# Replacing the Strassen form of the w_bs product with plain row products, with the merge, operand splits and weight-remainder paths rearranged around it

A Trainium2 kernel in Tile, reviewed for correctness before it was run.

## The reference

~~~python
import math
import jax, jax.numpy as jnp
from jax import lax
import numpy as np
D_MODEL = 1024
BATCH = 1
SEQ = 1024
DEPTH = 1
PLE_DIM = 256
NORM_EPS = 1e-6
S5_WIDTH = 512
S5_GROUP = 16
S5_GROUPS = S5_WIDTH // S5_GROUP
S5_STATE = 64
S5_DT_MIN = 1e-3
S5_DT_MAX = 1e-1
LRU_WIDTH = 1280
LRU_HEADS = 10
LRU_HEAD_DIM = LRU_WIDTH // LRU_HEADS
LRU_C = 8.0
CONV_WIDTH = 4
IN_SPLITS = (
    S5_WIDTH,
    2 * S5_WIDTH,
    2 * S5_WIDTH + LRU_WIDTH,
    2 * S5_WIDTH + 2 * LRU_WIDTH,
    2 * S5_WIDTH + 2 * LRU_WIDTH + D_MODEL,
)
IN_COLS = 2 * S5_WIDTH + 2 * LRU_WIDTH + 2 * D_MODEL
kernel_name = 'hybrid_s5_rglru_gated_parallel'
def rms_norm(x, g):
    xf = x.astype(jnp.float32)
    y = xf * lax.rsqrt(jnp.mean(xf * xf, axis=-1, keepdims=True) + NORM_EPS)
    return (y * g.astype(jnp.float32)).astype(x.dtype)
def _linear_combine(e1, e2):
    a1, b1 = e1
    a2, b2 = e2
    return (a1 * a2, a2 * b1 + b2)
def s5_ssm(u, a_re, a_im, log_dt, b_re, b_im, c_re, c_im, d_skip):
    f32 = jnp.float32
    bsz, seqlen, _ = u.shape
    uf = u.astype(f32)
    ug = uf.reshape(bsz, seqlen, S5_GROUPS, S5_GROUP)
    lam = lax.complex(a_re.astype(f32), a_im.astype(f32))
    dt = jnp.exp(log_dt.astype(f32))[:, None]
    a_bar = jnp.exp(lam * dt)
    zoh = (a_bar - 1.0) / lam
    b = lax.complex(b_re.astype(f32), b_im.astype(f32))
    b_bar = zoh[..., None] * b
    bu = lax.complex(jnp.einsum('blgc,gnc->lbgn', ug, jnp.real(b_bar)),
                     jnp.einsum('blgc,gnc->lbgn', ug, jnp.imag(b_bar)))
    a_seq = jnp.broadcast_to(a_bar[None, None], (seqlen, 1, S5_GROUPS, S5_STATE))
    _, states = lax.associative_scan(_linear_combine, (a_seq, bu), axis=0)
    y = (jnp.einsum('lbgn,gcn->blgc', jnp.real(states), c_re.astype(f32))
         - jnp.einsum('lbgn,gcn->blgc', jnp.imag(states), c_im.astype(f32)))
    y = y.reshape(bsz, seqlen, S5_WIDTH) + d_skip.astype(f32) * uf
    return y.astype(u.dtype)
def causal_depthwise_conv(x, w, b):
    y = lax.conv_general_dilated(
        x, w[:, None, :].astype(x.dtype), window_strides=(1,),
        padding=[(CONV_WIDTH - 1, 0)],
        dimension_numbers=('NWC', 'WIO', 'NWC'),
        feature_group_count=x.shape[-1])
    return y + b
def rg_lru(x, w_a, b_a, w_x, b_x, lam):
    f32 = jnp.float32
    bsz, seqlen, _ = x.shape
    xf = x.astype(f32)
    xh = xf.reshape(bsz, seqlen, LRU_HEADS, LRU_HEAD_DIM)
    r = jax.nn.sigmoid(jnp.einsum('blhi,hij->blhj', xh, w_a.astype(f32)).reshape(bsz, seqlen, LRU_WIDTH)
                       + b_a.astype(f32))
    i = jax.nn.sigmoid(jnp.einsum('blhi,hij->blhj', xh, w_x.astype(f32)).reshape(bsz, seqlen, LRU_WIDTH)
                       + b_x.astype(f32))
    log_a = -LRU_C * r * jax.nn.softplus(-lam.astype(f32))
    a = jnp.exp(log_a)
    mult = jnp.sqrt(-jnp.expm1(2.0 * log_a))
    _, h = lax.associative_scan(_linear_combine, (a, mult * (i * xf)), axis=1)
    return h.astype(x.dtype)
def setup_inputs(seed: int = 0) -> dict:
    key = jax.random.key(seed)
    ks = jax.random.split(key, 32)
    f32 = jnp.float32
    def nrm(k, shape, scale):
        return jax.random.normal(k, shape, f32) * scale
    L, D, G, N, C, HD = DEPTH, D_MODEL, S5_GROUPS, S5_STATE, S5_GROUP, LRU_HEAD_DIM
    x = nrm(ks[0], (BATCH, SEQ, D), 1.0)
    p = nrm(ks[1], (DEPTH, BATCH, SEQ, PLE_DIM), 1.0)
    g_pre = 1.0 + nrm(ks[2], (L, D), 0.05)
    w_in = nrm(ks[3], (L, D, IN_COLS), D ** -0.5)
    s5_a_re = -0.5 + nrm(ks[4], (L, G, N), 0.01)
    s5_a_im = math.pi * jnp.arange(N, dtype=f32)[None, None, :] + nrm(ks[5], (L, G, N), 0.01)
    s5_log_dt = jax.random.uniform(ks[6], (L, G), f32, math.log(S5_DT_MIN), math.log(S5_DT_MAX))
    s5_b_re = nrm(ks[7], (L, G, N, C), C ** -0.5)
    s5_b_im = nrm(ks[8], (L, G, N, C), C ** -0.5)
    s5_c_re = nrm(ks[9], (L, G, C, N), N ** -0.5)
    s5_c_im = nrm(ks[10], (L, G, C, N), N ** -0.5)
    s5_d = nrm(ks[11], (L, S5_WIDTH), 1.0)
    w_glu = nrm(ks[12], (L, S5_WIDTH, 2 * S5_WIDTH), S5_WIDTH ** -0.5)
    w_bs = nrm(ks[13], (L, S5_WIDTH, D), S5_WIDTH ** -0.5)
    conv_w = nrm(ks[14], (L, CONV_WIDTH, LRU_WIDTH), CONV_WIDTH ** -0.5)
    conv_b = nrm(ks[15], (L, LRU_WIDTH), 0.01)
    lru_w_a = nrm(ks[16], (L, LRU_HEADS, HD, HD), HD ** -0.5)
    lru_b_a = nrm(ks[17], (L, LRU_WIDTH), 0.01)
    lru_w_x = nrm(ks[18], (L, LRU_HEADS, HD, HD), HD ** -0.5)
    lru_b_x = nrm(ks[19], (L, LRU_WIDTH), 0.01)
    a_c = jax.random.uniform(ks[20], (L, LRU_WIDTH), f32, 0.9, 0.999)
    sig = a_c ** (1.0 / LRU_C)
    lru_lambda = jnp.log(sig) - jnp.log1p(-sig)
    w_bl = nrm(ks[21], (L, LRU_WIDTH, D), LRU_WIDTH ** -0.5)
    w_out = nrm(ks[22], (L, D, D), D ** -0.5)
    g_post = 1.0 + nrm(ks[23], (L, D), 0.05)
    w_ple = nrm(ks[24], (L, PLE_DIM, D), PLE_DIM ** -0.5)
    w_ple_gate = nrm(ks[25], (L, D, D), D ** -0.5)
    return {
        'x': x, 'p': p, 'g_pre': g_pre, 'w_in': w_in,
        's5_a_re': s5_a_re, 's5_a_im': s5_a_im, 's5_log_dt': s5_log_dt,
        's5_b_re': s5_b_re, 's5_b_im': s5_b_im, 's5_c_re': s5_c_re, 's5_c_im': s5_c_im,
        's5_d': s5_d, 'w_glu': w_glu, 'w_bs': w_bs,
        'conv_w': conv_w, 'conv_b': conv_b,
        'lru_w_a': lru_w_a, 'lru_b_a': lru_b_a, 'lru_w_x': lru_w_x, 'lru_b_x': lru_b_x,
        'lru_lambda': lru_lambda, 'w_bl': w_bl, 'w_out': w_out, 'g_post': g_post,
        'w_ple': w_ple, 'w_ple_gate': w_ple_gate,
    }
def reference(x, p, g_pre, w_in, s5_a_re, s5_a_im, s5_log_dt, s5_b_re, s5_b_im,
              s5_c_re, s5_c_im, s5_d, w_glu, w_bs, conv_w, conv_b,
              lru_w_a, lru_b_a, lru_w_x, lru_b_x, lru_lambda, w_bl, w_out, g_post,
              w_ple, w_ple_gate):
    for i in range(DEPTH):
        h = rms_norm(x, g_pre[i])
        proj = h @ w_in[i]
        s5_x, s5_g, lru_x, lru_g, gate_s, gate_l = jnp.split(proj, IN_SPLITS, axis=-1)
        y_s = s5_ssm(s5_x, s5_a_re[i], s5_a_im[i], s5_log_dt[i], s5_b_re[i], s5_b_im[i],
                     s5_c_re[i], s5_c_im[i], s5_d[i])
        glu_a, glu_b = jnp.split(jax.nn.gelu(y_s) @ w_glu[i], 2, axis=-1)
        y_s = glu_a * jax.nn.sigmoid(glu_b) * jax.nn.silu(s5_g)
        z_s = y_s @ w_bs[i]
        c = causal_depthwise_conv(lru_x, conv_w[i], conv_b[i])
        y_l = rg_lru(c, lru_w_a[i], lru_b_a[i], lru_w_x[i], lru_b_x[i], lru_lambda[i])
        z_l = (y_l * jax.nn.silu(lru_g)) @ w_bl[i]
        merged = jax.nn.sigmoid(gate_s) * z_s + jax.nn.sigmoid(gate_l) * z_l
        x = x + rms_norm(merged @ w_out[i], g_post[i])
        x = x + (p[i] @ w_ple[i]) * jax.nn.sigmoid(x @ w_ple_gate[i])
    return x
_drawn_inputs = setup_inputs
def setup_inputs(seed=0):
    import zlib
    import numpy as np
    out = dict(_drawn_inputs(seed))
    spreads = {}
    factors = {'s5_a_re': 200.0,
     'lru_b_a': 40.976,
     'lru_b_x': 25.912,
     's5_a_im': 29.096,
     's5_log_dt': 31.104,
     's5_b_re': 40.144,
     's5_b_im': 40.672,
     's5_c_re': 40.568,
     's5_c_im': 39.968}
    for name, (base, spread) in spreads.items():
        noise = np.random.default_rng([zlib.crc32(name.encode()), seed]).standard_normal(out[name].shape)
        drawn = base * np.exp(spread * noise) if base else spread * noise
        out[name] = __import__('jax').numpy.asarray(drawn.astype(out[name].dtype))
    for name, factor in factors.items():
        out[name] = (out[name] * factor).astype(out[name].dtype)
    return out
~~~

## The kernel before

This version passed the check below.

Parts that the change does not touch are left out, as marked.

~~~python
import math
from contextlib import ExitStack
import concourse.bass as bass
import concourse.tile as tile
from concourse import mybir
from concourse._compat import with_exitstack
from concourse.masks import make_identity
F32 = mybir.dt.float32
F32R = mybir.dt.float32r
I32 = mybir.dt.int32
AF = mybir.ActivationFunctionType
ALU = mybir.AluOpType
PSUM = bass.MemoryType.PSUM
DRAM = bass.MemoryType.DRAM
P = 128
NT = 1024
HT = 512
ND = 8
NS = 4
NL = 10
EPS = 1e-6
MAGIC = 12582912.0
# ... lines 23 to 25 left out
TWO_PI = (6.28125, 0.0019340515136718750, 1.2552365660667419e-06, -4.6957524e-10)
CPAR = (("g_pre", 8), ("g_post", 8), ("lam", 10), ("b_a", 10), ("b_x", 10), ("conv_b", 10), ("conv_w", 40))
SPAR = (("a_re", 48), ("a_im", 48), ("log_dt", 48), ("d_skip", 32), ("b", 1024), ("c", 1024))
PARTS = ("A11", "S2", "A12", "S3", "S1", "A22", "S4")
def weight_plan():
    blocks, quads = [], []
    def chunk(names):
        first = len(blocks)
        blocks.extend(names)
        return (first, len(names))
    def cut(c):
        for o in range(0, c[1], 4):
            quads.append(("plain", c, o, min(4, c[1] - o)))
    def col(name, m, ks):
        return [(name, k, m) for k in ks]
    def plain(names):
        for o in range(0, len(names), 8):
            cut(chunk(names[o:o + 8]))
    def pairs(name, rows, nk, parts=PARTS):
        h = nk // 2
        lo, hi = range(h), range(h, nk)
        c0 = chunk([b for ks in (lo, hi) for r in rows for b in col(name, r[0], ks)])
        c1 = chunk([b for ks in (lo, hi) for r in rows for b in col(name, r[1], ks)])
        for part in parts:
            quads.append((part, c0, c1, 4))
    for m in range(0, ND, 2):
        plain(col("w_ple", m, range(2)) + col("w_ple", m + 1, range(2)))
    for m in range(0, NS, 2):
        for ks in (range(4), range(4, ND)):
            plain(col("w_in", m, ks) + col("w_in", m + 1, ks))
    for m in (*range(36, 44), *range(28, 36), 4, 5):
        plain(col("w_in", m, range(ND)))
    def gated(m, head):
        c = chunk(col("w_in", m, range(ND)))
        quads.append(("plain", c, 0, 4))
        if head >= 0:
            plain([("w_a", head, 0), ("w_x", head, 0)])
        quads.append(("plain", c, 4, 4))
    for m in range(NL):
        gated(8 + m, m - 1)
        plain(col("w_in", 18 + m, range(ND)))
    gated(6, NL - 1)
    plain(col("w_in", 7, range(ND)))
    for d in range(ND):
        if d == 3:
            for j in range(NS):
                plain(col("w_glu", 4 + j, range(NS)) + col("w_glu", j, range(NS)))
        if d == 0:
            for ks in (range(0, 4), range(4, 8), range(8, 10)):
                plain(col("w_bl", 0, ks) + col("w_bl", 1, ks))
        elif d > 1:
            for ks in (range(0, 8), range(8, 10)):
                plain(col("w_bl", d, ks))
    for d in range(0, ND, 4):
        pairs("w_bs", [(d, d + 1), (d + 2, d + 3)], NS)
    def outs(m, ks):
        cut(chunk(col("w_out", m, ks) + col("w_out", m + 2, ks)))
    lo, hi = range(4), range(4, 8)
    for m, ks in ((0, lo), (4, lo), (0, hi)):
        outs(m, ks)
    for m in range(0, ND, 2):
        c0, c1 = (chunk(col("w_out", m + i, range(ND))) for i in range(2))
        quads.extend((part, c0, c1, 4) for part in ("O2", "S3", "S1", "O4" if m else "S4"))
    for m, ks in ((1, hi), (5, hi), (4, hi)):
        outs(m, ks)
    cs = [chunk(col("w_ple_gate", m, range(ND))) for m in range(ND)]
    for h in range(2):
        if not h:
            for ks in (lo, hi):
                cut(chunk(col("w_ple_gate", 0, ks) + col("w_ple_gate", 1, ks)))
        for c in cs[0 if h else 2:]:
            cut(c)
    return blocks, quads
BLOCKS, QUADS = weight_plan()
FIRST = ("A11", "O2")
def chunk_users():
    last, begun = {}, {}
    for i, q in enumerate(QUADS):
        for c in q[1:2] if q[0] == "plain" else q[1:3]:
            if q[0] in FIRST or q[0] == "plain" and q[2] == 0:
                begun[c] = i
            last[begun[c], c] = i
    return last
LAST = chunk_users()
class Weights:
    RING = 6
    RAW = 4
    ON_CHIP = 8
    def __init__(self, ctx, tc, src):
        self.nc = tc.nc
        self.src = src
        self.rawp = ctx.enter_context(tc.tile_pool(name="wraw", bufs=self.RAW))
        self.tmp = ctx.enter_context(tc.tile_pool(name="wtmp", bufs=1))
        self.ring = ctx.enter_context(tc.tile_pool(name="wring", bufs=self.RING))
# ... lines 120 to 123 left out
        self.ready = []
        self.done = []
        self.owed = []
        self.sums = {}
        self.pos = 0
    def load(self, c):
        if c[1] == 2:
            t = self.tmp.tile([P, 2 * P], F32, tag="rawg", name=f"wraw{self.loads}")
        else:
            t = self.rawp.tile([P, 8 * P], F32, tag="raw", name=f"wraw{self.loads}")
        self.loads += 1
        self.nc.sync.dma_start(t[:, :c[1] * P], self.src[:, c[0] * P:(c[0] + c[1]) * P])
        return t
    def fetch(self, upto):
        while self.fetched <= min(upto, len(QUADS) - 1):
            q = QUADS[self.fetched]
            need = 2 if q[0] in FIRST else 1 if q[0] == "plain" and q[2] == 0 else 0
            small = need == 1 and q[1][1] == 2
            live = self.live[small] = [i for i in self.live[small] if i >= len(self.done) - len(self.owed)]
            if need + len(live) > (1 if small else self.RAW):
                return
            for c in q[1:1 + need]:
# ... lines 146 to 148 left out
    def sum(self, upto):
        G = self.nc.gpsimd
        while len(self.ready) <= min(upto, len(QUADS) - 1):
            i = len(self.ready)
            self.fetch(i)
            q = QUADS[i]
            s = self.sums
            if q[0] == "O2" and len(self.done) < i:
                return
            def add(name, a, b, op, into=None):
                if into is None:
                    s[name] = self.tmp.tile([P, HT], F32, tag=name, name=f"w{name}_{i}")
                else:
                    s[name] = s[into]
                G.tensor_tensor(s[name], s[a], s[b], op)
            if q[0] == "plain":
                _, c, o, n = q
                self.ready.append((self.raws[c][:, o * P:(o + n) * P], n))
                continue
            if q[0] in FIRST:
                r0, r1 = (self.raws[c] for c in q[1:3])
                s.update(A11=r0[:, :HT], A12=r0[:, HT:], A21=r1[:, :HT], A22=r1[:, HT:])
            if q[0] in ("S2", "O2"):
                self.lows(i)
                add("S1", "A21", "A22", ALU.add)
                add("S2", "S1", "A11", ALU.subtract)
            if q[0] in ("S4", "O4"):
                add("S4", "A12", "S2", ALU.subtract, "S2")
            if q[0] == "S3":
                add("S3", "A11", "A21", ALU.subtract, "A21")
            self.ready.append((s[q[0].replace("O", "S")], 4))
    def make(self, upto):
        nc = self.nc
        while len(self.done) <= min(upto, len(QUADS) - 1):
            i = len(self.done)
            self.sum(i)
            src, n = self.ready[i]
            t = self.ring.tile([P, 2, 4, P], F32R, tag="q", name=f"wq{i}")
            hi = t[:, 0].rearrange("p b m -> p (b m)")[:, :n * P]
            lo = t[:, 1].rearrange("p b m -> p (b m)")[:, :n * P]
            nc.scalar.activation(hi, src, AF.Copy)
            if i < self.ON_CHIP:
                self.owed.append((i, lo, src, hi))
            else:
                nc.scalar.activation(lo, src, AF.Copy, scale=-1.0)
                nc.gpsimd.dma_start(lo.bitcast(F32), src, accum_op=ALU.add)
            self.done.append(t)
    def lows(self, upto):
        while self.owed and self.owed[0][0] <= upto:
            _, lo, src, hi = self.owed.pop(0)
            self.nc.vector.tensor_tensor(lo, src, hi.bitcast(F32), ALU.subtract)
    def next(self):
        self.make(self.pos)
        self.lows(self.pos)
        t = self.done[self.pos]
        n = QUADS[self.pos][3]
        self.pos += 1
        return [(t[:, 0, b, :], t[:, 1, b, :]) for b in range(n)]
    def ahead(self, held=1):
        n = self.pos + self.RING - 1 - held
        self.make(n)
# ... lines 210 to 213 left out
def tile_hybrid_trunk(
    ctx: ExitStack,
    tc: tile.TileContext,
    x: bass.AP,
# ... lines 218 to 222 left out
):
    nc = tc.nc
    V, S, G, T = nc.vector, nc.scalar, nc.gpsimd, nc.tensor
    const = ctx.enter_context(tc.tile_pool(name="const", bufs=1))
    dram = ctx.enter_context(tc.tile_pool(name="dram", bufs=1, space=DRAM))
    px = ctx.enter_context(tc.tile_pool(name="px", bufs=2, space=PSUM))
    wide_ctx = ExitStack()
    pw2 = wide_ctx.enter_context(tc.tile_pool(name="pw2", bufs=3, space=PSUM))
    W = Weights(ctx, tc, w)
    pages = ctx.enter_context(tc.tile_pool(name="pages", bufs=1))
    page_pool = {i: pages for i in range(14)}
    def page(i, name, dt=F32R):
        return page_pool[i].tile([P, 2 * NT], dt, tag=f"pg{i}", name=name)
    ple_d = dram.tile([ND, P, NT], F32, name="ple_d")
    sgl_d = dram.tile([ND, P, NT], F32, name="sgl_d")
    sgs_d = dram.tile([ND, P, NT], F32, name="sgs_d")
    sil_d = dram.tile([NS, P, NT], F32, name="sil_d")
    ms_d = dram.tile([ND, P, NT], F32, name="ms_d")
    yl_d = dram.tile([P, NT], F32, name="yl_d")
    u_d = dram.tile([NS, 8, 16, 8, P], F32, name="u_d")
    y_d = dram.tile([NS, 8, 16, 8, P], F32, name="y_d")
    def cst(shape, name, value=None, dt=F32):
        t = const.tile(shape, dt, name=name)
# ... lines 246 to 262 left out
    HALF = [slice(0, HT), slice(HT, NT)]
    def split(hi, lo, src, eng=None):
        S.activation(hi, src, AF.Copy)
        (eng or V).tensor_tensor(lo, src, hi.bitcast(F32), ALU.subtract)
    def three(ps, wb, xb, start, stop, more=False):
        (wh, wl), (xh, xl) = wb, xb
        T.matmul(ps, wh, xh, start=start, stop=False, skip_group_check=more)
        T.matmul(ps, wh, xl, start=False, stop=False, skip_group_check=more)
        T.matmul(ps, wl, xh, start=False, stop=stop, skip_group_check=more)
    def bank(name):
        return pp.tile([P, HT], F32, tag="pp", name=name)
    def wide(name):
        return pw2.tile([P, NT], F32, tag="pw2", name=name)
    bg = []
    def tick():
        for g in list(bg):
            if next(g, bg) is bg:
                bg.remove(g)
    def drain():
        while bg:
            tick()
    def plain(nk, rhs, name, halves=(0, 1), wblocks=None):
        ps = {h: bank(f"ps_{name}_{h}") for h in halves}
        k = 0
        while k < nk:
# ... lines 288 to 293 left out
            if wblocks is None:
                tick()
        return ps
    def two(nk, rhs, name, pre=lambda k: None, ps=None):
        if ps is None:
            ps = [[bank(f"ps_{name}{t}_{h}") for h in range(2)] for t in range(2)]
        for k0 in range(0, nk, 4):
            wb = W.next()
            if k0 + 4 <= nk:
                wb += W.next()
            n = len(wb) // 2
            for k in range(k0, k0 + n):
                pre(k)
                if k % 2 == 0:
                    W.ahead(2)
                for t in range(2):
                    for h in range(2):
                        three(ps[t][h], wb[t * n + k - k0], rhs(k, h), k == 0, k == nk - 1)
                tick()
        return ps
    def rows(rhs, name, nk=ND, between=lambda q: False):
        ps = wide(f"ps_{name}")
        k, held = 0, 1
        while k < nk:
            W.ahead(held)
            for wb in W.next():
                for h in range(2):
                    three(ps[:, HALF[h]], wb, rhs(k, h), k == 0, k == nk - 1)
                k += 1
                if k % 2 == 0:
                    tick()
            held = 1 + bool(between(k // 4 - 1))
        return ps
    def strassen(ops, kh, npr, u2, name, dest, done, post=lambda: None):
        rng = range(npr)
        def run(op, banks, start):
            W.ahead()
            q = W.next()
            for i in rng:
                for k in range(kh):
                    three(banks[i], q[i * kh + k], ops[op](k), start and k == 0, k == kh - 1, not start)
            tick()
        def banks(n):
            return [bank(f"{name}{n}{i}") for i in rng]
        xs = banks("X")
        run("B11", xs, True)
        for i in rng:
            S.activation(u2[i], xs[i], AF.Copy)
        post()
        ys = banks("Y")
        run("T2", ys, True)
        for i in rng:
            V.tensor_tensor(u2[i], u2[i], ys[i], ALU.add)
        post()
        run("B21", xs, False)
        for i in rng:
            done(i, "11", xs[i])
        post()
        mid = [("T3", banks("Z"), "21", "T4"), ("T1", banks("W"), "12", "B22")]
        c22 = [dest(i, "22") for i in rng]
        for n, (op, bs, _, _) in enumerate(mid):
            run(op, bs, True)
            for i in rng:
                V.tensor_tensor(c22[i], c22[i] if n else u2[i], bs[i], ALU.add)
                if n:
                    done(i, "22", c22[i])
            post()
        for n, (_, bs, which, op) in enumerate(mid):
            run(op, bs, False)
            for i in rng:
                c = dest(i, which)
                c = u2[i] if n and c is None else c
                V.tensor_tensor(c, u2[i], bs[i], ALU.add)
                done(i, which, c)
            post()
    def build_ops(q, ops, lo_eng):
        q11, q12, q21, q22 = q
        split(*ops["B11"], q11, lo_eng())
        split(*ops["B22"], q22, lo_eng())
        yield
        V.tensor_tensor(q11, q12, q11, ALU.subtract)
        V.tensor_tensor(q12, q22, q12, ALU.subtract)
        V.tensor_tensor(q22, q22, q11, ALU.subtract)
        split(*ops["T2"], q22, lo_eng())
        yield
        split(*ops["B21"], q21, lo_eng())
        V.tensor_tensor(q21, q21, q22, ALU.subtract)
        split(*ops["T3"], q12, lo_eng())
        yield
        split(*ops["T1"], q11, lo_eng())
        split(*ops["T4"], q21, lo_eng())
        yield
    def tok_rstd(v, ssqs, n, name, res, diag):
        nch = n // P
        ps = px.tile([P, HT], F32, tag="px", name=f"pst_{name}")
        for c in range(nch):
            for j, ssq in enumerate(ssqs):
                T.matmul(ps[:, c:c + 1], ssq[:, c * P:(c + 1) * P], ones[:, 0:1], start=j == 0, stop=j == len(ssqs) - 1)
        yield
        v = v.rearrange("p (i n) -> p i n", i=4)
# ... lines 394 to 402 left out
        for h in range(n // HT):
            pb = px.tile([P, HT], F32, tag="px", name=f"psb_{name}_{h}")
# ... lines 405 to 408 left out
            for c in range(4):
                cc = 4 * h + c
                T.matmul(pb[:, c * P:(c + 1) * P], ones, diag[:, cc, :], start=True, stop=True)
            res.append(pb)
        yield
    def pexp(take, src, n):
        x0, kf, q, e, m1 = (take(n) for _ in range(5))
        si = take(n).bitcast(I32)
        V.tensor_scalar(x0, src, -87.3, 89.0, ALU.max, ALU.min)
        yield
        V.tensor_scalar(kf, x0, LOG2E, MAGIC, ALU.mult, ALU.add)
# ... lines 420 to 444 left out
    def weave(*gens):
        gens = list(gens)
        while gens:
# ... lines 448 to 450 left out
            yield
    def quarter(t):
        return t.rearrange("p (k n) -> p k n", n=HT)
    tc.swap_default_side()
    s5x = ExitStack()
    sk = s5x.enter_context(tc.tile_pool(name="sk", bufs=1))
    pctx = ExitStack()
    prob = pctx.enter_context(tc.tile_pool(name="prob", bufs=1))
    pro = pctx.enter_context(tc.tile_pool(name="pro", bufs=1))
    x_half = [pool.tile([P, 4, NT], F32, name=f"xt{i}") for i, pool in enumerate((pro, prob))]
    def xt(k, s=slice(0, NT)):
        return x_half[k // 4][:, k % 4, s]
    def two_rows(i, name, dt=F32):
# ... lines 464 to 470 left out
    NPAR = sum(n for _, n in SPAR)
    NPT = NPAR - 2048
    pt = scratch[:, :NPT]
    braw = page(7, "braw", F32)
    ET = mybir.EngineType
    ctx.enter_context(tc.manual_schedule(engines={ET.PE, ET.DVE, ET.Activation, ET.Pool}))
    sgn = sk.tile([P, 1], F32, name="sgn")
    bb = sk.tile([P, 2, 512], F32, name="bb")
    d_skip = sk.tile([16, 32], F32, name="d_skip")
    r8 = sk.tile([P, 16], F32, name="r8")
    sinp = sk.tile([P, 160], F32, name="sinp")
    cosp = sk.tile([P, 160], F32, name="cosp")
    pw = sk.tile([P, 2, 9, 32], F32, name="pw")
    toep = sk.tile([P, 4, P], F32, name="toep")
    tq = sk.tile([P, 4, 32], F32, name="tq")
    G.memset(toep, 0.0)
    G.memset(sgn, 1.0)
    G.memset(sgn[64:], -1.0)
    def load_x(ks):
        for k in ks:
            nc.sync.dma_start(xt(k), x[k * P:(k + 1) * P, :])
# ... lines 492 to 667 left out
    stats = tok_rstd(pro.tile([P, 4 * ND], F32, name="rs_pre"), ssqs, NT, "pre", rb, sdp[:, 1])
# ... lines 669 to 736 left out
    u_out(2, u2, lambda h: pro.tile([P, HT], F32, tag=f"up{h}", name=f"up{h}"))
    drain()
    pctx.close()
    ev = s5x.enter_context(tc.tile_pool(name="ev", bufs=2))
    wk = s5x.enter_context(tc.tile_pool(name="wk", bufs=1))
    cc = wk.tile([P, 2, 512], F32, tag="cc", name="cc")
# ... lines 743 to 747 left out
    def s5_table(hb):
        i0 = 2 * hb
        tt = wk.tile([P, 2, 2, P], F32, tag="tt", name=f"tt{hb}", bufs=2)
        s5["tt", hb] = tt
        sb = wk.tile([P, 2, 2, 64], F32, tag="sb", name=f"sb{hb}")
# ... lines 753 to 768 left out
    def s5_out_weights(hb):
        if hb == 0:
            G.tensor_tensor(cc[:, 0], cc[:, 0], sgn.to_broadcast([P, 512]), ALU.mult)
        ca = wk.tile([P, 4, 9, 16], F32, tag="ca", name=f"ca{hb}", bufs=2)
        s5["ca", hb] = ca
        t9 = wk.tile([P, 576], F32, tag="kt", name=f"t9_{hb}").rearrange("p (g d c) -> p g d c", g=4, d=9)
# ... lines 775 to 779 left out
    def s5_main(hb, table, before):
        b, i0, g0 = hb // 2, 2 * hb, 4 * (hb % 2)
        ta = wk.tile([P, 2, 2, P], F32, tag="ta", name=f"ta{hb}")
        tb = wk.tile([P, 2, 2, P], F32, tag="tb", name=f"tb{hb}")
# ... lines 784 to 792 left out
        dec = wk.tile([P, 2, P], F32, tag="dec", name=f"dec{hb}")
        V.tensor_copy(dec, r8[:, i0:i0 + 2].unsqueeze(2).to_broadcast([P, 2, P]))
        V.memset(dec[:, :, 0:1], 0.0)
        dd = wk.tile([16, 4, 16], F32, tag="dd", name=f"dd{hb}")
# ... lines 797 to 801 left out
        U = wk.tile([P, 4, P], F32, tag="U", name=f"U{hb}")
        nc.sync.dma_start(U, u_d[b][g0:g0 + 4].rearrange("g c j k -> (c j) g k"))
        ps = px.tile([P, HT], F32, tag="px", name=f"pwin{hb}")
        for g in range(4):
            T.transpose(ps[:, g * P:(g + 1) * P], wt[:, g].rearrange("p c j -> p (c j)"), ident)
        win = wk.tile([P, 4, P], F32, tag="win", name=f"win{hb}")
        S.activation(win.rearrange("p g n -> p (g n)"), ps, AF.Copy)
        yield
        kt = wk.tile([P, 576], F32, tag="kt", name=f"kt{hb}")[:16, :HT].rearrange("p (g m) -> p g m", g=4)
        ps = px.tile([P, HT], F32, tag="px", name=f"pkt{hb}")
# ... lines 812 to 819 left out
        pin = px.tile([P, 2, 2, P], F32, tag="px", name=f"pin{hb}")
# ... lines 821 to 824 left out
        pq = wk.tile([P, 4, P], F32, tag="win", name=f"pq{hb}").rearrange("p (r i) n -> p r i n", r=2)
# ... lines 826 to 828 left out
        q = wk.tile([P, 2, 2, P], F32, tag="q", name=f"q{hb}")
# ... lines 830 to 853 left out
        def finish():
            for _ in table:
                pass
            ysb = wk.tile([P, 4, P], F32, tag="ysb", name=f"ysb{hb}")
            ps = px.tile([P, HT], F32, tag="px", name=f"py{hb}")
# ... lines 859 to 881 left out
    def ev_tile(name):
        return ev.tile([P, NT], F32, tag="c", name=name)
# ... lines 884 to 898 left out
    l1 = lctx.enter_context(tc.tile_pool(name="l1", bufs=1))
# ... lines 900 to 905 left out
    def lru_head(m):
        w_ = [conv_w[:, 4 * m + j:4 * m + j + 1] for j in range(4)]
        c = l1.tile([P, NT], F32, tag="c", name=f"c{m}", bufs=2)
        g = l1.tile([P, NT], F32, tag="g", name=f"g{m}", bufs=2)
        r, i, ta, sq = (l1.tile([P, NT], F32, tag=n, name=f"{n}{m}") for n in ("r", "i", "ta", "sq"))
        chl = l1.tile([P, 2, NT], F32R, tag="chl", name=f"chl{m}")
# ... lines 912 to 923 left out
        def gates(h):
            if h == 0:
                held.extend(W.next())
            for t, b, bias in ((r, held[0], b_a), (i, held[1], b_x)):
                ps = px.tile([P, HT], F32, tag="px", name=f"pg{m}{h}")
# ... lines 929 to 933 left out
        def late():
# ... lines 935 to 945 left out
            t = l1.tile([P, NT], F32, tag=f"yr{m}", name=f"yr{m}") if m in (6, 7) else g
            V.tensor_tensor(t, sq, g, ALU.mult)
            yl_raw[m] = t
            if m == NL - 1:
                nc.sync.dma_start(yl_d, t)
            if m < 6:
                yl_page(m)
                S.activation(yl[m][:, 0], t, AF.Copy)
                yield
                V.tensor_tensor(yl[m][:, 1], t, yl[m][:, 0].bitcast(F32), ALU.subtract)
        return conv, early, gate, gates
    between = lambda q: False
    for m in range(NL):
        conv, early, gate, gates = lru_head(m)
        conv(rows(hplain, f"rx{m}", between=between))
        bg.append(early())
        gate(rows(hplain, f"rg{m}"))
        between = gates
    def op_pages(names, idx):
        t = {n: page(i, f"{names}{n}").rearrange("p (s k n) -> p s k n", s=2, k=2)
             for n, i in zip(("B11", "T2", "B21", "T3", "T1", "T4", "B22"), idx)}
        return t, {n: (lambda k, v=v: (v[:, 0, k, :], v[:, 1, k, :])) for n, v in t.items()}
    gel = []
    def gel_load():
        for i in range(2):
            gel.append(page(i, f"gel{i}", F32).rearrange("p (b n) -> p b n", b=2))
        for b in range(NS):
            v = gel[b // 2][:, b % 2].rearrange("p (j k) -> p j k", j=8)
            for g in range(8):
                nc.sync.dma_start(v[16 * g:16 * g + 16], y_d[b][:, :, g].rearrange("j c k -> c j k"))
    light(6, sil_d[2], True, lambda name: l1.tile([P, NT], F32, tag="c", name=name, bufs=2), between=between)
    light(7, sil_d[3], True, lambda name: l1.tile([P, 2, NT], F32R, tag="chl", name=name).bitcast(F32)[:, 0])
    drain()
    gel_load()
    for m in range(6, NL):
        t = yl_page(m)
        if m % 2:
            V.tensor_copy(yl[m][:, 0], yl_raw[m])
        else:
            S.activation(yl[m][:, 0], yl_raw[m], AF.Copy)
        V.tensor_tensor(yl[m][:, 1], yl_raw[m], t[:, 0], ALU.subtract)
    lctx.close()
    rp = ctx.enter_context(tc.tile_pool(name="rp", bufs=1))
    page_pool.update({i: rp for i in (14, 15, 16, 17, 18)})
    h2 = ctx.enter_context(tc.tile_pool(name="h2", bufs=1))
    geo = []
    def gel_build():
        for _ in range(5):
            yield
        for b in range(NS):
            t = page(12 + b, f"geo{b}").rearrange("p (s n) -> p s n", s=2)
            geo.append(t)
            S.activation(t[:, 0], gel[b // 2][:, b % 2], AF.Copy)
            yield
            V.tensor_tensor(t[:, 1], gel[b // 2][:, b % 2], t[:, 0].bitcast(F32), ALU.subtract)
            yield
    def ylr(k, h):
        return yl[k][:, 0, HALF[h]], yl[k][:, 1, HALF[h]]
    def bl(ds):
        gs = {}
        for d in ds:
            gs[d] = h2.tile([P, NT], F32, tag=f"g{d % 2}", name=f"blg{d}")
            nc.sync.dma_start(gs[d], sgl_d[d])
        if len(ds) > 1:
            ps = [wide(f"ps_bl{d}") for d in ds]
            two(NL, ylr, "bl", ps=[[t[:, HALF[h]] for h in range(2)] for t in ps])
        else:
            ps = [rows(ylr, f"bl{ds[0]}", nk=NL)]
        for t, d in zip(ps, ds):
            V.tensor_tensor(gs[d], gs[d], t, ALU.mult)
            nc.sync.dma_start(ms_d[d], gs[d])
    bg.append(gel_build())
    bl((0, 1))
    bl((2,))
    drain()
    ysf = [page(i, f"ysf{i}", F32).rearrange("p (k n) -> p k n", k=2) for i in range(2)]
    def ysr(j):
        return ysf[j // 2][:, j % 2]
    for j in range(NS):
        nc.sync.dma_start(ysr(j), sil_d[j])
    et = page(11, "et", F32).rearrange("p (i n) -> p i n", i=2)
    def ger(k, h):
        return geo[k][:, 0, HALF[h]], geo[k][:, 1, HALF[h]]
    def by_slot(t):
        return t.rearrange("p (k j) -> p j k", j=8)
    for j in range(NS):
        t, y = et[:, j % 2], ysr(j)
        pb = rows(ger, f"eb{j}", nk=NS)
        S.activation(by_slot(t), pb.rearrange("p (j k) -> p j k", j=8), AF.Sigmoid)
        V.tensor_tensor(t, t, y, ALU.mult)
        pa = rows(ger, f"ea{j}", nk=NS)
        V.tensor_tensor(by_slot(y), by_slot(t), pa.rearrange("p (j k) -> p j k", j=8), ALU.mult)
    yt, yop = op_pages("ys", range(12, 19))
    def ys_build():
        t = yl_page(NL - 1)
        nc.sync.dma_start(t[:, 1], yl_d)
        yield
        V.tensor_copy(yl[NL - 1][:, 0], t[:, 1])
        V.tensor_tensor(yl[NL - 1][:, 1], t[:, 1], t[:, 0], ALU.subtract)
        for kk in range(2):
            yield from build_ops([ysf[a // 2][:, kk, HALF[a % 2]] for a in range(4)],
                                 {n: [v[:, s, kk, :] for s in range(2)] for n, v in yt.items()}, lambda: V)
    bg.append(ys_build())
    for d in range(3, ND):
        bl((d,))
    drain()
    wide_ctx.close()
    pp = ctx.enter_context(tc.tile_pool(name="pp", bufs=6, space=PSUM))
    mpg = ((7, 8, 12, 13), (14, 15, 16, 17))
    def quads8(idx, name):
        t = [[quarter(page(idx[2 * s + q], f"{name}{s}{q}")) for q in range(2)] for s in range(2)]
        return lambda s, k: t[s][k // 4][:, k % 4, :]
    mg = {q: quarter(page(i, f"mg{q}", F32)) for q, i in ((11, 3), (21, 4), (12, 5), (22, 6))}
    mop = {}
    def op(name, i):
        mop[name] = [quarter(page(i + s, f"m{name}{s}")) for s in range(2)]
    def lagged(lo, src, hi, eng=None, copy=False):
        if copy:
            V.tensor_copy(hi, src)
        else:
            S.activation(hi, src, AF.Copy)
        late.append((eng or V, lo, src, hi))
        flush(1)
    def flush(n=0):
        while len(late) > n:
            eng, lo, src, hi = late.pop(0)
            eng.tensor_tensor(lo, src, hi.bitcast(F32), ALU.subtract)
    def op_split(name, k, src, copy=False):
        lagged(mop[name][1][:, k, :], src, mop[name][0][:, k, :], V, copy)
    op("B11", 7)
    op("B21", 9)
    gsp = [quarter(page(i, f"gsp{i}", F32)) for i in (0, 11)]
    mlp = quarter(page(1, "mlp", F32))
    ftp = quarter(page(2, "ftp", F32))
    slot = [0, 0]
    todo, late, mls = [], [], []
    def prefetch():
        while len(mls) < min(len(todo), 3):
            _, _, row, h = todo[len(mls)]
            slot[1] += 1
            ml = mlp[:, slot[1] % 4, :]
            nc.sync.dma_start(ml, ms_d[row][:, HALF[h]])
            mls.append(ml)
    def merge(n):
        for _ in range(min(n, len(todo))):
            g, v, row, h = todo.pop(0)
            ml = mls.pop(0)
            prefetch()
            if v is not None:
                V.tensor_tensor(g, g, v, ALU.mult)
            m_ = mg[10 * (1 + row // 4) + 1 + h][:, row % 4, :]
            (G if row % 4 == 1 else V).tensor_tensor(m_, g, ml, ALU.add)
            if h:
                continue
            op_split(f"B{1 + row // 4}1", row % 4, m_)
    for d in range(0, ND, 4):
        def dest(i, which, d=d):
            return None if which == "12" else ftp[:, 2 * int(which[1]) - 2 + i, :]
        def done(i, which, v, d=d):
            row, h = d + 2 * i + int(which[0]) - 1, int(which[1]) - 1
            n = slot[0] = slot[0] + 1
            g = gsp[n // 4 % 2][:, n % 4, :]
            nc.sync.dma_start(g, sgs_d[row][:, HALF[h]])
            if which == "11":
                V.tensor_tensor(g, g, v, ALU.mult)
                v = None
            todo.append((g, v, row, h))
            prefetch()
        ut = h2.tile([P, NT], F32, tag=f"g{d // 4}", name=f"Fu{d}")
        u2 = [ut[:, HALF[i]] for i in range(2)]
        strassen(yop, 2, 2, u2, f"F{d}", dest, done, post=lambda: merge(1 + len(todo) // 4))
    x1p = []
    def x1(k, h):
        return x1p[k // 2][:, k % 2, HALF[h]]
    def out_ops():
        merge(len(todo))
        yield
        tmp = quarter(page(1, "mtmp", F32))
        op("T2", 12)
        op("T3", 14)
        for k in range(4):
            q11, q12, q22 = (mg[q][:, k, :] for q in (11, 12, 22))
            V.tensor_tensor(q11, q12, q11, ALU.subtract)
            G.tensor_tensor(q12, q22, q12, ALU.subtract)
            V.tensor_tensor(tmp[:, k, :], q22, q11, ALU.subtract)
            op_split("T2", k, tmp[:, k, :])
            if k % 2:
                yield
        for name, i, q in (("T3", 14, 12), ("T1", 16, 11), ("B22", 7, 22)):
            if name != "T3":
                op(name, i)
            for k in range(4):
                op_split(name, k, mg[q][:, k, :], name != "T3" and k % 2 == 1)
            if name == "B22":
                flush()
            yield
        for k in range(4):
            t4 = mg[21][:, k, :]
            V.tensor_tensor(t4, t4, tmp[:, k, :], ALU.subtract)
            yield
    def last_op():
        op("T4", 12)
        for k in range(4):
            op_split("T4", k, mg[21][:, k, :])
            if k % 2:
                yield
        flush()
        for i in (3, 4, 5, 6):
            x1p.append(page(i, f"x1{i}", F32).rearrange("p (k n) -> p k n", k=2))
        for k in range(ND):
            nc.sync.dma_start(x1p[k // 2][:, k % 2], x[k * P:(k + 1) * P, :])
    bg.append(out_ops())
    mix = {1: [None] * 2, 0: [None] * 2}
    sq, ssq = ([t[:, HALF[i]] for i in range(2)] for t in (
        h2.tile([P, NT], F32, tag=f"g{j}", name=n) for j, n in enumerate(("sq", "ssq"))))
    counts, pending = [0, 0], [[], []]
    def mixt(row, h):
        if mix[h][row // 4] is None:
            mix[h][row // 4] = quarter(page(((0, 2), (18, 11))[h][row // 4], f"mix{h}{row // 4}", F32))
        return mix[h][row // 4][:, row % 4, :]
    def square(h, src):
        n = counts[h]
        counts[h] += 1
        if n == 0:
            S.activation(ssq[h], src, AF.Square)
        else:
            add_square(h)
            S.activation(sq[n % 2], src, AF.Square)
            pending[h].append(sq[n % 2])
    def add_square(h):
# ... lines 1176 to 1178 left out
    def product(ps, name, start):
        W.ahead()
        hi, lo = mop[name]
        for k, wb in enumerate(W.next()):
            three(ps, wb, (hi[:, k, :], lo[:, k, :]), start and k == 0, k == 3, not start)
        tick()
    xs = [bank(f"oX{p}") for p in range(4)]
    for p_ in range(4):
        product(xs[p_], "B11", True)
        S.activation(mixt(2 * p_, 1), xs[p_], AF.Copy)
        if p_ > 1:
            S.activation(mixt(2 * p_, 0), xs[p_], AF.Copy)
    for p_ in range(2):
        product(xs[p_], "B21", False)
        S.activation(mixt(2 * p_, 0), xs[p_], AF.Copy)
        square(0, xs[p_])
    add_square(0)
    for p_ in range(4):
        u, c21, c22 = mixt(2 * p_, 1), mixt(2 * p_ + 1, 0), mixt(2 * p_ + 1, 1)
        ps = bank(f"oY{p_}")
        product(ps, "T2", True)
        V.tensor_tensor(u, u, ps, ALU.add)
        if p_ == 3:
            bg.append(last_op())
        ps = bank(f"oZ{p_}")
        product(ps, "T3", True)
        V.tensor_tensor(c21, u, ps, ALU.add)
        ps = bank(f"oW{p_}")
        product(ps, "T1", True)
        V.tensor_tensor(c22, c21, ps, ALU.add)
        V.tensor_tensor(u, u, ps, ALU.add)
        square(1, c22)
        ps = bank(f"oV{p_}")
        product(ps, "B22", True)
        V.tensor_tensor(u, u, ps, ALU.add)
        square(1, u)
# ... lines 1215 to 1217 left out
    def post_half(h):
        out_ = []
        while squares[h]:
            square(h, squares[h].pop(0))
            yield
        add_square(h)
# ... lines 1224 to 1287 left out
def kernel(**inputs):
# ... lines 1289 to 1300 left out
    def states(v):
        return np.concatenate([np.tile(v.T, (2, 1)), v.reshape(16, P).T], axis=1)
    def stacked(re, im):
        def rows(t):
            return t.transpose(1, 0, 2).reshape(64, 512)
        return np.concatenate([np.concatenate([rows(t) for t in (re, im)]),
                               np.concatenate([rows(t) for t in (im, re)])], axis=1)
    v = {
# ... lines 1309 to 1318 left out
        "d_skip": np.tile(a["s5_d"][0].reshape(32, 16).T, (8, 1)),
# ... lines 1320 to 1331 left out
    aps = [
        nc.dram_tensor(n, t.shape, mybir.dt.from_np(t.dtype), kind="ExternalInput").ap()
        for n, t in arrays.items()
    ]
    aps.append(nc.dram_tensor("out_t", (NT, NT), F32, kind="ExternalOutput").ap())
# ... lines 1337 to 1341 left out
~~~

## The change

The product of the GLU output with `w_bs` stops using the Strassen scheme and becomes eight plain `rows` products in the order `F_ROWS`. Each result is multiplied by its gate straight out of PSUM, and the other branch is added by an accumulating DMA from `ms_d`. The operands of the following `w_out` Strassen product are built row by row in background generators while later rows run. Weight remainders move to the Vector engine, except plain quads of `w_bs`, `w_out` and `w_ple_gate`, which keep the accumulating DMA.

~~~diff
--- before.py
+++ after.py
@@ -25,9 +25,9 @@
 LN2_LO = -2.12194440e-4
 TWO_PI = (6.28125, 0.0019340515136718750, 1.2552365660667419e-06, -4.6957524e-10)
 CPAR = (("g_pre", 8), ("g_post", 8), ("lam", 10), ("b_a", 10), ("b_x", 10), ("conv_b", 10), ("conv_w", 40))
 SPAR = (("a_re", 48), ("a_im", 48), ("log_dt", 48), ("d_skip", 32), ("b", 1024), ("c", 1024))
-PARTS = ("A11", "S2", "A12", "S3", "S1", "A22", "S4")
+F_ROWS = (0, 1, 4, 2, 5, 3, 6, 7)
 def weight_plan():
     blocks, quads = [], []
     def chunk(names):
         first = len(blocks)
@@ -40,15 +40,8 @@
         return [(name, k, m) for k in ks]
     def plain(names):
         for o in range(0, len(names), 8):
             cut(chunk(names[o:o + 8]))
-    def pairs(name, rows, nk, parts=PARTS):
-        h = nk // 2
-        lo, hi = range(h), range(h, nk)
-        c0 = chunk([b for ks in (lo, hi) for r in rows for b in col(name, r[0], ks)])
-        c1 = chunk([b for ks in (lo, hi) for r in rows for b in col(name, r[1], ks)])
-        for part in parts:
-            quads.append((part, c0, c1, 4))
     for m in range(0, ND, 2):
         plain(col("w_ple", m, range(2)) + col("w_ple", m + 1, range(2)))
     for m in range(0, NS, 2):
         for ks in (range(4), range(4, ND)):
@@ -75,10 +68,10 @@
                 plain(col("w_bl", 0, ks) + col("w_bl", 1, ks))
         elif d > 1:
             for ks in (range(0, 8), range(8, 10)):
                 plain(col("w_bl", d, ks))
-    for d in range(0, ND, 4):
-        pairs("w_bs", [(d, d + 1), (d + 2, d + 3)], NS)
+    for n in range(0, ND, 2):
+        plain([b for d in F_ROWS[n:n + 2] for b in col("w_bs", d, range(NS))])
     def outs(m, ks):
         cut(chunk(col("w_out", m, ks) + col("w_out", m + 2, ks)))
     lo, hi = range(4), range(4, 8)
     for m, ks in ((0, lo), (4, lo), (0, hi)):
@@ -96,9 +89,9 @@
         for c in cs[0 if h else 2:]:
             cut(c)
     return blocks, quads
 BLOCKS, QUADS = weight_plan()
-FIRST = ("A11", "O2")
+FIRST = ("O2",)
 def chunk_users():
     last, begun = {}, {}
     for i, q in enumerate(QUADS):
         for c in q[1:2] if q[0] == "plain" else q[1:3]:
@@ -109,9 +102,9 @@
 LAST = chunk_users()
 class Weights:
     RING = 6
     RAW = 4
-    ON_CHIP = 8
+    BY_DMA = ("w_bs", "w_out", "w_ple_gate")
     def __init__(self, ctx, tc, src):
         self.nc = tc.nc
         self.src = src
         self.rawp = ctx.enter_context(tc.tile_pool(name="wraw", bufs=self.RAW))
@@ -167,9 +160,9 @@
                 continue
             if q[0] in FIRST:
                 r0, r1 = (self.raws[c] for c in q[1:3])
                 s.update(A11=r0[:, :HT], A12=r0[:, HT:], A21=r1[:, :HT], A22=r1[:, HT:])
-            if q[0] in ("S2", "O2"):
+            if q[0] == "O2":
                 self.lows(i)
                 add("S1", "A21", "A22", ALU.add)
                 add("S2", "S1", "A11", ALU.subtract)
             if q[0] in ("S4", "O4"):
@@ -186,13 +179,14 @@
             t = self.ring.tile([P, 2, 4, P], F32R, tag="q", name=f"wq{i}")
             hi = t[:, 0].rearrange("p b m -> p (b m)")[:, :n * P]
             lo = t[:, 1].rearrange("p b m -> p (b m)")[:, :n * P]
             nc.scalar.activation(hi, src, AF.Copy)
-            if i < self.ON_CHIP:
-                self.owed.append((i, lo, src, hi))
-            else:
+            q = QUADS[i]
+            if q[0] == "plain" and BLOCKS[q[1][0]][0] in self.BY_DMA:
                 nc.scalar.activation(lo, src, AF.Copy, scale=-1.0)
                 nc.gpsimd.dma_start(lo.bitcast(F32), src, accum_op=ALU.add)
+            else:
+                self.owed.append((i, lo, src, hi))
             self.done.append(t)
     def lows(self, upto):
         while self.owed and self.owed[0][0] <= upto:
             _, lo, src, hi = self.owed.pop(0)
@@ -323,67 +317,8 @@
                 if k % 2 == 0:
                     tick()
             held = 1 + bool(between(k // 4 - 1))
         return ps
-    def strassen(ops, kh, npr, u2, name, dest, done, post=lambda: None):
-        rng = range(npr)
-        def run(op, banks, start):
-            W.ahead()
-            q = W.next()
-            for i in rng:
-                for k in range(kh):
-                    three(banks[i], q[i * kh + k], ops[op](k), start and k == 0, k == kh - 1, not start)
-            tick()
-        def banks(n):
-            return [bank(f"{name}{n}{i}") for i in rng]
-        xs = banks("X")
-        run("B11", xs, True)
-        for i in rng:
-            S.activation(u2[i], xs[i], AF.Copy)
-        post()
-        ys = banks("Y")
-        run("T2", ys, True)
-        for i in rng:
-            V.tensor_tensor(u2[i], u2[i], ys[i], ALU.add)
-        post()
-        run("B21", xs, False)
-        for i in rng:
-            done(i, "11", xs[i])
-        post()
-        mid = [("T3", banks("Z"), "21", "T4"), ("T1", banks("W"), "12", "B22")]
-        c22 = [dest(i, "22") for i in rng]
-        for n, (op, bs, _, _) in enumerate(mid):
-            run(op, bs, True)
-            for i in rng:
-                V.tensor_tensor(c22[i], c22[i] if n else u2[i], bs[i], ALU.add)
-                if n:
-                    done(i, "22", c22[i])
-            post()
-        for n, (_, bs, which, op) in enumerate(mid):
-            run(op, bs, False)
-            for i in rng:
-                c = dest(i, which)
-                c = u2[i] if n and c is None else c
-                V.tensor_tensor(c, u2[i], bs[i], ALU.add)
-                done(i, which, c)
-            post()
-    def build_ops(q, ops, lo_eng):
-        q11, q12, q21, q22 = q
-        split(*ops["B11"], q11, lo_eng())
-        split(*ops["B22"], q22, lo_eng())
-        yield
-        V.tensor_tensor(q11, q12, q11, ALU.subtract)
-        V.tensor_tensor(q12, q22, q12, ALU.subtract)
-        V.tensor_tensor(q22, q22, q11, ALU.subtract)
-        split(*ops["T2"], q22, lo_eng())
-        yield
-        split(*ops["B21"], q21, lo_eng())
-        V.tensor_tensor(q21, q21, q22, ALU.subtract)
-        split(*ops["T3"], q12, lo_eng())
-        yield
-        split(*ops["T1"], q11, lo_eng())
-        split(*ops["T4"], q21, lo_eng())
-        yield
     def tok_rstd(v, ssqs, n, name, res, diag):
         nch = n // P
         ps = px.tile([P, HT], F32, tag="px", name=f"pst_{name}")
         for c in range(nch):
@@ -960,12 +895,8 @@
         conv(rows(hplain, f"rx{m}", between=between))
         bg.append(early())
         gate(rows(hplain, f"rg{m}"))
         between = gates
-    def op_pages(names, idx):
-        t = {n: page(i, f"{names}{n}").rearrange("p (s k n) -> p s k n", s=2, k=2)
-             for n, i in zip(("B11", "T2", "B21", "T3", "T1", "T4", "B22"), idx)}
-        return t, {n: (lambda k, v=v: (v[:, 0, k, :], v[:, 1, k, :])) for n, v in t.items()}
     gel = []
     def gel_load():
         for i in range(2):
             gel.append(page(i, f"gel{i}", F32).rearrange("p (b n) -> p b n", b=2))
@@ -1027,36 +958,38 @@
     def ger(k, h):
         return geo[k][:, 0, HALF[h]], geo[k][:, 1, HALF[h]]
     def by_slot(t):
         return t.rearrange("p (k j) -> p j k", j=8)
+    ys = []
     for j in range(NS):
         t, y = et[:, j % 2], ysr(j)
         pb = rows(ger, f"eb{j}", nk=NS)
         S.activation(by_slot(t), pb.rearrange("p (j k) -> p j k", j=8), AF.Sigmoid)
         V.tensor_tensor(t, t, y, ALU.mult)
         pa = rows(ger, f"ea{j}", nk=NS)
         V.tensor_tensor(by_slot(y), by_slot(t), pa.rearrange("p (j k) -> p j k", j=8), ALU.mult)
-    yt, yop = op_pages("ys", range(12, 19))
-    def ys_build():
+        ys.append(page((16, 17, 18, 0)[j], f"ys{j}").rearrange("p (s n) -> p s n", s=2))
+        S.activation(ys[j][:, 0], y, AF.Copy)
+        V.tensor_tensor(ys[j][:, 1], y, ys[j][:, 0].bitcast(F32), ALU.subtract)
+    def yl_last():
         t = yl_page(NL - 1)
         nc.sync.dma_start(t[:, 1], yl_d)
         yield
         V.tensor_copy(yl[NL - 1][:, 0], t[:, 1])
         V.tensor_tensor(yl[NL - 1][:, 1], t[:, 1], t[:, 0], ALU.subtract)
-        for kk in range(2):
-            yield from build_ops([ysf[a // 2][:, kk, HALF[a % 2]] for a in range(4)],
-                                 {n: [v[:, s, kk, :] for s in range(2)] for n, v in yt.items()}, lambda: V)
-    bg.append(ys_build())
+    bg.append(yl_last())
     for d in range(3, ND):
         bl((d,))
     drain()
-    wide_ctx.close()
-    pp = ctx.enter_context(tc.tile_pool(name="pp", bufs=6, space=PSUM))
     mpg = ((7, 8, 12, 13), (14, 15, 16, 17))
     def quads8(idx, name):
         t = [[quarter(page(idx[2 * s + q], f"{name}{s}{q}")) for q in range(2)] for s in range(2)]
         return lambda s, k: t[s][k // 4][:, k % 4, :]
-    mg = {q: quarter(page(i, f"mg{q}", F32)) for q, i in ((11, 3), (21, 4), (12, 5), (22, 6))}
+    mgt = []
+    def mgrow(d):
+        return mgt[d // 2][:, d % 2]
+    def mg(q, k):
+        return mgrow(k + 4 * (q // 20))[:, HALF[q % 10 - 1]]
     mop = {}
     def op(name, i):
         mop[name] = [quarter(page(i + s, f"m{name}{s}")) for s in range(2)]
     def lagged(lo, src, hi, eng=None, copy=False):
@@ -1073,89 +1006,71 @@
     def op_split(name, k, src, copy=False):
         lagged(mop[name][1][:, k, :], src, mop[name][0][:, k, :], V, copy)
     op("B11", 7)
     op("B21", 9)
-    gsp = [quarter(page(i, f"gsp{i}", F32)) for i in (0, 11)]
-    mlp = quarter(page(1, "mlp", F32))
-    ftp = quarter(page(2, "ftp", F32))
-    slot = [0, 0]
-    todo, late, mls = [], [], []
-    def prefetch():
-        while len(mls) < min(len(todo), 3):
-            _, _, row, h = todo[len(mls)]
-            slot[1] += 1
-            ml = mlp[:, slot[1] % 4, :]
-            nc.sync.dma_start(ml, ms_d[row][:, HALF[h]])
-            mls.append(ml)
-    def merge(n):
-        for _ in range(min(n, len(todo))):
-            g, v, row, h = todo.pop(0)
-            ml = mls.pop(0)
-            prefetch()
-            if v is not None:
-                V.tensor_tensor(g, g, v, ALU.mult)
-            m_ = mg[10 * (1 + row // 4) + 1 + h][:, row % 4, :]
-            (G if row % 4 == 1 else V).tensor_tensor(m_, g, ml, ALU.add)
-            if h:
-                continue
-            op_split(f"B{1 + row // 4}1", row % 4, m_)
-    for d in range(0, ND, 4):
-        def dest(i, which, d=d):
-            return None if which == "12" else ftp[:, 2 * int(which[1]) - 2 + i, :]
-        def done(i, which, v, d=d):
-            row, h = d + 2 * i + int(which[0]) - 1, int(which[1]) - 1
-            n = slot[0] = slot[0] + 1
-            g = gsp[n // 4 % 2][:, n % 4, :]
-            nc.sync.dma_start(g, sgs_d[row][:, HALF[h]])
-            if which == "11":
-                V.tensor_tensor(g, g, v, ALU.mult)
-                v = None
-            todo.append((g, v, row, h))
-            prefetch()
-        ut = h2.tile([P, NT], F32, tag=f"g{d // 4}", name=f"Fu{d}")
-        u2 = [ut[:, HALF[i]] for i in range(2)]
-        strassen(yop, 2, 2, u2, f"F{d}", dest, done, post=lambda: merge(1 + len(todo) // 4))
+    mgt = [page(3 + i, f"mg{i}", F32).rearrange("p (k n) -> p k n", k=2) for i in range(4)]
+    op("T2", 12)
+    op("T3", 14)
+    tmp = quarter(page(1, "mtmp", F32))
+    gsp = page(11, "gsp", F32).rearrange("p (k n) -> p k n", k=2)
+    late, gls = [], []
+    def sgs_load():
+        n = len(gls)
+        if n < ND:
+            g = gsp[:, n // 2 % 2] if n % 2 else h2.tile([P, NT], F32, tag=f"g{n // 2 % 2}", name=f"gs{n}")
+            nc.sync.dma_start(g, sgs_d[F_ROWS[n]])
+            gls.append(g)
+    def merged(d):
+        yield
+        yield
+        k = d % 4
+        if d < 4:
+            op_split("B11", k, mg(11, k))
+            return
+        op_split("B21", k, mg(21, k))
+        q11, q12, q22, t = mg(11, k), mg(12, k), mg(22, k), tmp[:, k % 2, :]
+        V.tensor_tensor(q11, q12, q11, ALU.subtract)
+        V.tensor_tensor(t, q22, q11, ALU.subtract)
+        op_split("T2", k, t)
+        yield
+        V.tensor_tensor(q12, q22, q12, ALU.subtract)
+        op_split("T3", k, q12)
+        V.tensor_tensor(mg(21, k), mg(21, k), t, ALU.subtract)
+        flush()
+    def ysr_(k, h):
+        return ys[k][:, 0, HALF[h]], ys[k][:, 1, HALF[h]]
+    for _ in range(3):
+        sgs_load()
+    for n, d in enumerate(F_ROWS):
+        sgs_load()
+        ps = rows(ysr_, f"F{d}", nk=NS)
+        V.tensor_tensor(mgrow(d), gls[n], ps, ALU.mult)
+        G.dma_start(mgrow(d), ms_d[d], accum_op=ALU.add)
+        bg.append(merged(d))
+    wide_ctx.close()
+    pp = ctx.enter_context(tc.tile_pool(name="pp", bufs=6, space=PSUM))
     x1p = []
     def x1(k, h):
         return x1p[k // 2][:, k % 2, HALF[h]]
     def out_ops():
-        merge(len(todo))
-        yield
-        tmp = quarter(page(1, "mtmp", F32))
-        op("T2", 12)
-        op("T3", 14)
-        for k in range(4):
-            q11, q12, q22 = (mg[q][:, k, :] for q in (11, 12, 22))
-            V.tensor_tensor(q11, q12, q11, ALU.subtract)
-            G.tensor_tensor(q12, q22, q12, ALU.subtract)
-            V.tensor_tensor(tmp[:, k, :], q22, q11, ALU.subtract)
-            op_split("T2", k, tmp[:, k, :])
-            if k % 2:
-                yield
-        for name, i, q in (("T3", 14, 12), ("T1", 16, 11), ("B22", 7, 22)):
-            if name != "T3":
-                op(name, i)
+        for name, i, q in (("T1", 16, 11), ("B22", 7, 22)):
+            op(name, i)
             for k in range(4):
-                op_split(name, k, mg[q][:, k, :], name != "T3" and k % 2 == 1)
-            if name == "B22":
-                flush()
-            yield
-        for k in range(4):
-            t4 = mg[21][:, k, :]
-            V.tensor_tensor(t4, t4, tmp[:, k, :], ALU.subtract)
-            yield
+                op_split(name, k, mg(q, k), k % 2 == 1)
+                if k % 2:
+                    flush()
+                    yield
     def last_op():
         op("T4", 12)
         for k in range(4):
-            op_split("T4", k, mg[21][:, k, :])
+            op_split("T4", k, mg(21, k))
             if k % 2:
                 yield
         flush()
         for i in (3, 4, 5, 6):
             x1p.append(page(i, f"x1{i}", F32).rearrange("p (k n) -> p k n", k=2))
         for k in range(ND):
             nc.sync.dma_start(x1p[k // 2][:, k % 2], x[k * P:(k + 1) * P, :])
-    bg.append(out_ops())
     mix = {1: [None] * 2, 0: [None] * 2}
     sq, ssq = ([t[:, HALF[i]] for i in range(2)] for t in (
         h2.tile([P, NT], F32, tag=f"g{j}", name=n) for j, n in enumerate(("sq", "ssq"))))
     counts, pending = [0, 0], [[], []]
@@ -1187,8 +1102,9 @@
         product(xs[p_], "B11", True)
         S.activation(mixt(2 * p_, 1), xs[p_], AF.Copy)
         if p_ > 1:
             S.activation(mixt(2 * p_, 0), xs[p_], AF.Copy)
+    bg.append(out_ops())
     for p_ in range(2):
         product(xs[p_], "B21", False)
         S.activation(mixt(2 * p_, 0), xs[p_], AF.Copy)
         square(0, xs[p_])
~~~

## The check

The check is the build for the chip, then a run in the instruction-level simulator with its race detector on. The run must end, and the outputs must be finite and agree with the reference within bounds. The ways it can end:

A. it passes
B. a data race: two accesses to the same memory (SBUF, PSUM or DRAM) that nothing orders, a PSUM bank conflict among them
C. a semaphore race: a wait that different increments can meet, or an increment or clear that is not ordered with a wait and can change what the wait sees
D. deadlock or hang: instructions wait on each other for ever, whether the build finds the cycle, the simulator stops, or the run times out
E. NaN or inf turns up in an output or on the way
F. wrong values: finite, but they differ from the reference by more than the check allows
G. a read of memory that was never written or still holds another tile's data, or an access out of bounds
H. the build refuses the kernel: no space, an operand or instruction that the hardware rules do not allow, or a check of the builder such as low-precision accumulation
I. the chip stops the program with an error

## The review, before the run

**Background splits against the products that read them (least trust).** `op_split` calls `lagged`, which writes the high part at once, queues the low part in `late`, and calls `flush(1)`. The newest low part therefore stays unemitted until another `lagged` or a `flush()`. For `d < 4`, `merged` does `op_split("B11", k, mg(11, k))` and then `return`, with no flush.

`rows` with `nk=NS` ticks twice per call, and `merged` yields twice before working. A row's split thus runs in the first tick of the second `rows` after its own. With `F_ROWS = (0, 1, 4, 2, 5, 3, 6, 7)`:
- Row 0 splits in F4. Row 1 splits in F2 and pushes out B11 low 0.
- Row 4 works in F5, pushes out B11 low 1, and ends with `flush()`.
- Row 2 splits in F3. Row 5 works in F6, pushes out B11 low 2, and flushes.
- Row 3 is appended after F3. F6 gives it its two yields, and the first tick of F7 runs `op_split("B11", 3, ...)`. `late` now holds B11 low 3.
- `merged(6)` only takes its two yields in F7. `merged(7)` is appended after F7.

Nothing between there and the first `product(xs[0], "B11", True)` ticks or flushes. That product emits `three(ps, wb, (hi[:, k, :], lo[:, k, :]), ...)` for k = 0..3, and `tick()` comes only afterwards. In that tick, `merged(6)` reaches `op_split("B21", 2, ...)`, whose `flush(1)` finally emits the write of `lo[:, 3, :]`.

The matmul reading `lo[:, 3, :]` therefore precedes its write in program order. Tile sees a write after a read and makes the subtract wait for the matmul, so there is no race and no deadlock. `lo` is page 8, which by the page layout last held a `yl` tile; its fourth quarter has not been written by the new tile. The simulator refuses such a read.

The old code finished the B11 splits during the first Strassen pass, and later B21 splits pushed the last low part out.

**Other splits.** B21, T2 and T3 for row 7 finish in the ticks of the third and fourth B11 products, before the first B21 product. T1 and B22 take four ticks and are complete before their first use. In-place updates of `q11` and `mg(21, k)` follow the low parts that read their old values.

**Weight remainders (second doubt).** Strassen parts are now in `owed`. `S4` overwrites the S2 tile in place, three quads after `O2`. `ahead` makes up to `pos + 4`, so S4's sum can be emitted when `pos` is one before O2. With lows emitted only by `next`, the O2 remainder would read S4.

The `w_bl` small chunks recur every three quads with one `rawg` slot. With owed lows, `fetch` could return early and `self.raws[c]` would fail. Both close if the unseen tail of `ahead` emits lows far enough past `pos`, before any further sums.

**Weight order.** Four chunks of eight blocks in `F_ROWS` order give one four-block quad per `rows` call. This matches.

**PSUM.** `px` uses 2 banks and `pw2` uses 3×2, which makes 8. `wide_ctx.close()` now follows the last wide read, and `pp` then takes 6. Safe.

**Pages.** `ys[3]` takes page 0 after rows 0 and 1 of `ysf` have been consumed. `mgt` (3–6), B11/B21 (7–10), T2/T3 (12–15) and `gsp` (11) follow the last `yl`, `geo` and `et` readers. `tmp` on page 1 follows `ysf[1]`. Safe.

**Gate buffers.** The four alternating buffers (`g0`, `gsp[0]`, `g1`, `gsp[1]`) are each reloaded after their multiply was emitted. Safe.

**Accumulating DMA.** `G.dma_start(mgrow(d), ms_d[d], accum_op=ALU.add)` runs on the Pool queue with equal dtypes. The Trainium skill's page "DMA: Bandwidth & Descriptors" ties accumulation to that queue. Tile orders it after the multiply and before the split. Safe.

Chances: A 3%, B 2%, C 1%, D 2%, E 2%, F 7%, G 77%, H 5%, I 1%.

Forecast: G.

## The result

The version read memory that it had not written, or went out of bounds.

~~~text
RuntimeError: Attempt to read data for sbuf tensor mB111_5526 (id: 506) accessed memory that's potentially conflicting with
  - yl4_3744 (line 229, id: 356)
~~~

## The repair

A later version passed the same check. Against the failing version:

~~~diff
--- before.py
+++ after.py
@@ -1019,18 +1019,19 @@
             g = gsp[:, n // 2 % 2] if n % 2 else h2.tile([P, NT], F32, tag=f"g{n // 2 % 2}", name=f"gs{n}")
             nc.sync.dma_start(g, sgs_d[F_ROWS[n]])
             gls.append(g)
     def merged(d):
         yield
         yield
         k = d % 4
         if d < 4:
             op_split("B11", k, mg(11, k))
+            flush()
             return
         op_split("B21", k, mg(21, k))
         q11, q12, q22, t = mg(11, k), mg(12, k), mg(22, k), tmp[:, k % 2, :]
         V.tensor_tensor(q11, q12, q11, ALU.subtract)
         V.tensor_tensor(t, q22, q11, ALU.subtract)
         op_split("T2", k, t)
         yield
         V.tensor_tensor(q12, q22, q12, ALU.subtract)
         op_split("T3", k, q12)
~~~

## Why

**The fault.** `lagged` writes the high part at once, puts the low part in `late` and calls `flush(1)`. The newest low part therefore stays unemitted until another `lagged` or a `flush()` follows. In `merged`, the branch for `d < 4` does `op_split("B11", k, mg(11, k))` and then `return`, with no flush after it. Its last low part depends on some later split coming before the first B11 product.

**The count.** `rows` with `nk=NS` calls `tick()` at k = 2 and k = 4, so twice per call. `merged(d)` is appended after its own `rows`. It spends one call's two ticks on its two yields and does its split in the first tick of the call after that. For `F_ROWS = (0, 1, 4, 2, 5, 3, 6, 7)`:

- During row 4's `rows`, `merged(0)` leaves B11 low 0 in `late`.
- During row 2's `rows`, `merged(1)` pushes out low 0 and leaves low 1.
- During row 5's `rows`, `merged(4)` pushes out low 1; it ends with `flush()`.
- During row 3's `rows`, `merged(2)` leaves low 2.
- During row 6's `rows`, `merged(5)` pushes out low 2 and flushes. `merged(3)` uses up its two yields.
- During row 7's `rows`, `merged(3)` runs `op_split("B11", 3, ...)` and leaves low 3. `merged(6)` only uses up its yields.

`merged(7)` is then appended and the loop ends. The next `tick()` is the one at the end of `product(xs[0], "B11", True)`, after that product's twelve matmuls have been emitted. For k = 3 the second matmul of `three` reads `lo[:, 3, :]`, whose only writer is the subtract still held in `late`. That subtract comes out in the tick just after, when `merged(6)` splits B21.

**The message.** `op("B11", 7)` names its tiles `mB110` and `mB111`, on pages 7 and 8. `mB111` is the low half. The tile already holds its slot, because three of its quarters have been written. The bytes of the fourth still belong to the page's earlier tenant, which the tool names as `yl4`. Tile orders by emission, so it makes the late subtract wait for the matmul. That gives no race and no deadlock, only a read ahead of its write.

**The repair.** The single added `flush()` emits low 3 inside row 7's `rows`, ahead of the first product. The matmul then waits for the subtract and reads the intended bytes. This cures the fault and does not merely quiet the check: the missing write now precedes the read. For rows 0 to 2 the new flush only brings forward subtracts that already came in time.

**What has nothing to do with it.** The repaired version passed with every other changed line as it was. That covers `BY_DMA` and the `owed` path, the removal of the `strassen` arithmetic, the accumulating DMA from `ms_d`, the page numbers and the later opening of `pp`. None of them is needed to explain the failure.

**Not settled.** The evidence does not show what the added flush costs in time, since it gives up the lag between the copy and the subtract. It does not show whether another order in `F_ROWS` would have passed without the flush.

## On a chip

By the code (not run on a chip), yes: nothing shown would stop the read, and because the subtract is ordered after the matmul, the first B11 product would always use the leftover bytes of `yl4` in place of row 3's low part. Going by the `yl[k][:, 1, HALF[h]]` layout, those bytes are probably `yl4`'s own low part, so the error may be only about the size of one missing rounding correction in `xs[0]`. Whether it would exceed the check's bounds is not shown.

## The review in hindsight

The forecast was right and named the tile, the quarter and the kind of earlier tenant. The deciding step was to note that `flush(1)` leaves one item behind and then count ticks row by row: "`late` now holds B11 low 3", with "Nothing between there and the first `product(xs[0], "B11", True)` ticks or flushes". A second good step was to separate this from a race: the write comes later in program order, so Tile orders it after the read.

The weight-remainder paragraph stayed conditional ("Both close if the unseen tail of `ahead` emits lows"), because the end of `ahead` is among the lines left out. The repaired version passed with those lines unchanged, so neither doubt showed itself in the check.

One thing in the code supported the finding and was not used. The other generators shown that call `op_split` flush after their last split: the second branch of `merged`, the loop in `out_ops`, and `last_op`. Of these, the B11 branch is the only one that returns with an item still queued.

## What to carry to other kernels

When a helper delays a write by one call, find for every producer which later call or flush emits its last item, and check that this comes before the first reader in emission order. Redo the count whenever the order or number of background steps changes, because a later step that used to push the item out may now come after the reader. Tile takes the order of a read and a write of the same bytes from the order in which they are emitted, so a write emitted after its reader is made to wait for it: the reader takes unwritten or stale bytes, and the pair is not a race. If those bytes are the tile's own earlier contents, the sign may be wrong values and not a refused read.
